# A change to a kernel

A Trainium2 kernel in raw Bass. Each change is traced through the code before it is run; then its result is given, and at the end why.

## The inputs

From the reference program:

~~~python
D_MODEL = 1024
BATCH = 1
SEQ = 512
DEPTH = 2
DEC_BATCH = 8
DEC_SEQ = 8
PAST_LEN = 1024
PAGE_SIZE = 128
HEAD_DIM = 64
POOL_WINDOWS = (2, 4, 8, 16)
POOL_GROUP = D_MODEL // 16
POOL_WIDTH = POOL_GROUP * len(POOL_WINDOWS)
POOL_BUF = max(POOL_WINDOWS) - 1
ATT_WIDTH = 3 * D_MODEL // 8
ATT_HEADS = ATT_WIDTH // HEAD_DIM
DILATED_GROUPS = ((128, 1), (512, 4), (2048, 16))
ATT_BUF = max(w for w, _ in DILATED_GROUPS)
ROPE_DIM = HEAD_DIM // 4
ROPE_THETA = 500000.0
NEG_INF = -1e30
RWKV_WIDTH = 3 * D_MODEL // 8
RWKV_HEADS = RWKV_WIDTH // HEAD_DIM
DECAY_LORA = 64
ICLR_LORA = 64
GATE_LORA = 128
RWKV_PROJ = 3 * RWKV_WIDTH + DECAY_LORA + ICLR_LORA + GATE_LORA
GN_EPS = HEAD_DIM * 1e-5
MIX_WIDTH = POOL_WIDTH + ATT_WIDTH + RWKV_WIDTH
IN_WIDTH = POOL_WIDTH + 3 * ATT_WIDTH + RWKV_PROJ
N_KEYS = 128
N_EXPERTS = N_KEYS * N_KEYS
PEER_HEADS = 8
PEER_TOPK = 16
PEER_QDIM = 256
PEER_BLOCK = 128
RMS_EPS = 1e-6
~~~

The reference program's inputs, by name, type and shape:

~~~text
x_prompt: float32 [1, 512, 1024]
x_sample: float32 [8, 8, 1024]
state_pool: float32 [2, 8, 15, 256]
cache_k: float32 [2, 8, 1024, 6, 64]
cache_v: float32 [2, 8, 1024, 6, 64]
state_shift: float32 [2, 8, 1408]
state_wkv: float32 [2, 8, 6, 64, 64]
norm1_g: float32 [2, 1024]
norm2_g: float32 [2, 1024]
final_g: float32 [1024]
w_in: float32 [2, 1024, 2816]
w_out: float32 [2, 1024, 1024]
pool_w: float32 [2, 4, 64, 64]
pool_scale: float32 [2, 256]
rwkv_mu: float32 [2, 1408]
rwkv_w0: float32 [2, 384]
rwkv_w_up: float32 [2, 64, 384]
rwkv_a0: float32 [2, 384]
rwkv_a_up: float32 [2, 64, 384]
rwkv_g_up: float32 [2, 128, 384]
rwkv_k_k: float32 [2, 384]
rwkv_k_a: float32 [2, 384]
rwkv_r_k: float32 [2, 6, 64]
rwkv_ln_w: float32 [2, 384]
rwkv_ln_b: float32 [2, 384]
peer_wq: float32 [2, 1024, 2048]
peer_subkeys: float32 [2, 8, 2, 128, 128]
peer_u: float32 [2, 16384, 1024]
peer_v: float32 [2, 16384, 1024]
~~~

## The kernel

This version passes the check below. Parts that the changes do not touch are left out, as marked.

~~~python
from contextlib import ExitStack, contextmanager
from collections import namedtuple
import numpy as np
import concourse.bass as bass
from concourse import mybir
F32 = mybir.dt.float32
F32R = mybir.dt.float32r
U32 = mybir.dt.uint32
BF16 = mybir.dt.bfloat16
ALU = mybir.AluOpType
ACT = mybir.ActivationFunctionType
X = mybir.AxisListType.X
P = 128
LAYERS = 2
D = 1024
KD = D // P
TP_, TS_ = 512, 64
T = TP_ + TS_
HALF = T // 2
NT = 5
ROWS = [P, P, P, P, TS_]
REQ, STEPS = 8, 8
PAST = 1024
HD = 64
HEADS = 6
PAIRS = HEADS // 2
RMS_EPS = 1e-6
GN_EPS = HD * 1e-5
POOL_BUF = 15
NEG = -1e30
BQ, BK, BV, BR = 2, 5, 8, 11
# ... lines 32 to 38 stand in the diff
NKEY = 128
CANDIDATES = [(0, 1, 16), (1, 4, 8), (4, 8, 4), (8, 16, 1)]
NCAND = sum((hi - lo) * width for lo, hi, width in CANDIDATES)
NB_Q = 16
TPAD = NT * P
EG = 2
NG = NKEY // EG
UNIT = 64
NU = T // UNIT
# ... lines 48 to 57 left out
def sbuf(nc, name, shape, dt):
    return nc.sbuf_tensor(f"{name}_{next(_serial)}", shape, dt)
def psum(nc, name, shape, dt):
    return nc.psum_tensor(f"{name}_{next(_serial)}", shape, dt)
class Steps:
    def __init__(self, eng, sem):
        self.eng, self.sem, self.n = eng, sem, 0
    def link(self, ins):
        ins.then_inc(self.sem, 1)
        self.n += 1
        self.eng.wait_ge(self.sem, self.n)
@contextmanager
def stage(nc, *names):
    with ExitStack() as ctx:
        sems = namedtuple("Semaphores", names)(*(ctx.enter_context(nc.semaphore(f"{n}_{next(_serial)}")) for n in names))
        with nc.Block() as block:
            yield block, sems
        with nc.Block() as tidy:
            @tidy.sync
            def _(sp):
                for sem in sems:
                    sp.sem_clear(sem)
def load_constants(nc, c):
    with stage(nc, "loaded") as (block, s):
        @block.sync
        def _(sp):
            for n, (dst, src) in enumerate(c):
                sp.dma_start(dst, src).then_inc(s.loaded, 16)
            sp.wait_ge(s.loaded, 16 * len(c))
def norm_transpose(nc, m, gain, head=None):
    with ExitStack() as ctx:
# ... lines 89 to 91 left out
        inv = ctx.enter_context(sbuf(nc, "norm_inv", [P, NT], F32))
        xn = ctx.enter_context(sbuf(nc, "norm_xn", [P, NT, D], F32))
        xg = ctx.enter_context(sbuf(nc, "norm_xg", [P, 2, 4, P], F32))
        ps = ctx.enter_context(psum(nc, "norm_ps", [P, 4, 4, P], F32))
        with stage(nc, "squares", "eps_added", "rooted", "dve_step", "scaled", "turned", "gained", "hi",
                   "lo", "w_in", "w_hi", "u_in") as (block, s):
            if head is not None:
                @block.sync
                def _(sp):
                    sp.dma_start(head.w[:], m.dram.peer_wq[m.l, 0:2].rearrange("b p k c -> p b k c")
                                 ).then_inc(s.w_in, 16)
                    sp.dma_start(m.u_raw0[:], m.dram.peer_uT[m.l, 0]).then_inc(s.u_in, 16)
                    sp.wait_ge(s.u_in, 16)
                @block.gpsimd
                def _(pool):
                    for j in range(2):
                        pool.wait_ge(s.w_hi, j + 1)
                        nc.gpsimd.tensor_tensor(head.w_lo[0][:, j], head.w[:, j], head.w_hi[0][:, j].bitcast(F32),
                                                ALU.subtract)
            @block.scalar
            def _(act):
# ... lines 113 to 120 left out
                for n in range(2 * NT):
                    i, r, k = n // 2, ROWS[n // 2], 4 * (n % 2)
                    act.wait_ge(s.gained, n + 1)
                    nc.scalar.activation(m.x_hi[:, k:k + 4, i * P:i * P + r], xg[:, n % 2, :, 0:r],
                                         ACT.Copy).then_inc(s.hi, 1)
                    if head is not None and n in (2, 5):
                        j = n // 3
                        act.wait_ge(s.w_in, 16)
                        nc.scalar.activation(head.w_hi[0][:, j], head.w[:, j], ACT.Copy).then_inc(s.w_hi, 1)
            @block.vector
            def _(dve):
# ... lines 132 to 147 left out
                for n in range(2 * NT):
                    i, r, k = n // 2, ROWS[n // 2], 4 * (n % 2)
                    dve.wait_ge(s.turned, n + 1)
# ... lines 151 to 159 left out
            def _(pe):
                for n in range(2 * NT):
                    i, r = n // 2, ROWS[n // 2]
                    pe.wait_ge(s.scaled, i + 1)
                    if n >= 4:
                        pe.wait_ge(s.gained, n - 3)
                    for q in range(4):
                        k = 4 * (n % 2) + q
                        ins = nc.tensor.transpose(ps[:, n % 4, q, 0:r], xn[0:r, i, k * P:(k + 1) * P],
                                                  m.ident[0:r, 0:r])
                    ins.then_inc(s.turned, 1)
# ... lines 171 to 174 left out
def project(nc, m, w, blocks, out):
    odd = blocks % 2
    with ExitStack() as ctx:
# ... lines 178 to 180 left out
        ps = ctx.enter_context(psum(nc, "proj_ps", [P, 4, 512], F32))
        with stage(nc, "even_in", "odd_in", "hi", "lo", "made", "copied_lo", "copied_hi") as (block, s):
            landed = (s.even_in, s.odd_in)
            @block.sync
            def _(sp):
                for j in range(2):
                    sp.dma_start(wb[:, j], w[j]).then_inc(landed[j], 16)
                def refill(i, j):
                    sp.wait_ge(s.lo, i * 2 + (j + 1))
                    sp.dma_start(wb[:, j], w[i * 2 + (2 + j)]).then_inc(landed[j], 16)
                with sp.Fori(0, blocks // 2 - 1) as i:
                    for j in range(2):
                        refill(i, j)
                if odd:
                    refill(blocks // 2 - 1, 0)
# ... lines 196 to 214 left out
            def _(act):
# ... lines 216 to 220 left out
                def copy(i, j):
                    act.wait_ge(s.made, i * 4 + (2 * j + 1))
                    nc.scalar.activation(out[:, bass.ds(i * 2 + j, 1), 0:HALF],
                                         ps[:, 2 * j:2 * j + 1, 0:HALF], ACT.Copy).then_inc(s.copied_lo, 1)
# ... lines 225 to 237 left out
            def _(dve):
# ... lines 239 to 242 left out
                def copy(i, j):
                    dve.wait_ge(s.made, i * 4 + (2 * j + 2))
                    nc.vector.tensor_copy(out[:, bass.ds(i * 2 + j, 1), HALF:T],
                                          ps[:, 2 * j + 1:2 * j + 2, 0:HALF]).then_inc(s.copied_hi, 1)
# ... lines 247 to 258 left out
def rotate(nc, m):
    with ExitStack() as ctx:
        tmp = ctx.enter_context(sbuf(nc, "rope_tmp", [P, T], F32))
        ps = ctx.enter_context(psum(nc, "rope_ps", [P, 4, 512], F32))
        vps = ctx.enter_context(psum(nc, "rope_vps", [P, 2, 512], F32))
        with stage(nc, "swapped", "mixed", "dve_step", "v_turned", "v_copied") as (block, s):
# ... lines 265 to 282 left out
            def _(dve):
                st = Steps(dve, s.dve_step)
                for b in range(6):
                    dve.wait_ge(s.swapped, 2 * b + 2)
                    src = ps[:, 2 * (b % 2):2 * (b % 2) + 2, 0:HALF]
# ... lines 288 to 295 left out
            def _(act):
                for i, r in enumerate(ROWS):
                    act.wait_ge(s.v_turned, i + 1)
                    nc.scalar.activation(m.v_tok[0:r, i, :], vps[0:r, i % 2, 0:PAIRS * P], ACT.Copy).then_inc(s.v_copied, 1)
class Pooling:
# ... lines 301 to 303 left out
        def sb(name, shape):
            return ctx.enter_context(sbuf(nc, name, shape, F32))
# ... lines 306 to 310 left out
        self.inv = sb("pool_inv", [P, 2, T])
# ... lines 312 to 330 left out
    def means(self, pool, s):
        nc, m, xp, xs, diff = self.nc, self.m, self.xp, self.xs, self.diff
        st = Steps(pool, s.pool_step)
# ... lines 334 to 342 left out
        for x, sums, other, wd in ((xp, self.sums_p, self.other_p, self.WP), (xs, self.sums_s, self.other_s, self.WS)):
            for a in range(2):
                for o in range(2):
# ... lines 346 to 349 left out
                    done, src, dst = 2, sums[:, a], other[:]
                    while done < win:
# ... lines 352 to 354 left out
                        src, dst = dst, src
# ... lines 356 to 391 left out
            def _(sp):
                sp.dma_start(lc[:], m.dram.count_prompt).then_inc(s.counts_in, 16)
                pooling.load(sp, s)
                sp.dma_start(m.dram.out_k[m.l], m.proj[:, BK:BK + PAIRS, :]).then_inc(s.stored, 16)
                sp.dma_start(m.dram.out_v[m.l], m.proj[:, BV:BV + PAIRS, :]).then_inc(s.stored, 16)
                for b in range(2):
                    sp.dma_start(m.dec_k[:, b], m.dram.cache_kT[m.l, b]).then_inc(s.cache_in, 16)
                    sp.dma_start(m.dec_v[:, b], m.dram.cache_v[m.l, b]).then_inc(s.cache_in, 16)
                pooling.store(sp, s)
                sp.wait_ge(s.stored, 32)
                sp.wait_ge(s.cache_in, 64)
# ... lines 403 to 466 left out
            def _(pool):
                pooling.means(pool, s)
# ... lines 469 to 504 left out
def attend_sample(nc, m):
# ... lines 506 to 508 left out
    H3 = HEADS * HD
# ... lines 510 to 653 left out
def rwkv_prepare(nc, m, r):
    rw = m.proj_rw[:]
    halves = [(c, half, slice(half * HALF, (half + 1) * HALF)) for c in range(PAIRS) for half in range(2)]
    with ExitStack() as ctx:
# ... lines 658 to 668 left out
        ps = ctx.enter_context(psum(nc, "rw_ps", [P, 6, 512], F32))
        with stage(nc, "loaded", "shifted", "stored", "dve_step", "act_step", "gates_in", "w_up", "w_read",
# ... lines 671 to 673 left out
            def _(sp):
                for dst, src in ((shift[:], m.dram.state_shift[m.l]), (mu[:], m.dram.rwkv_mu[m.l]), (vec[:], m.dram.rwkv_vec[m.l]),
                                 (wa_up[:], m.dram.rwkv_wa[m.l]), (g_up[:], m.dram.rwkv_g[m.l])):
                    sp.dma_start(dst, src).then_inc(s.loaded, 16)
                sp.dma_start(r.states[:], m.dram.state_wkv[m.l]).then_inc(s.states_in, 16)
                sp.wait_ge(s.lasts, 2)
                sp.dma_start(m.dram.p_shift[m.l], last_p[:]).then_inc(s.stored, 16)
                sp.dma_start(m.dram.s_shift[m.l], last_s[:]).then_inc(s.stored, 16)
                sp.wait_ge(s.states_in, 16)
                sp.wait_ge(s.stored, 32)
# ... lines 684 to 739 left out
            def _(pool):
                nc.gpsimd.memset(r.state[:], 0.0)
                for c in range(PAIRS):
                    pool.wait_ge(s.lengths, c + 1)
                    nc.gpsimd.tensor_tensor(r.kk[:, c, :], r.kk[:, c, :], sq[:, c, :], ALU.mult).then_inc(s.unit, 1)
            @block.vector
            def _(dve):
# ... lines 747 to 780 left out
                for lo, hi, n, w in ((0, TP_, NCH, CH), (TP_, T, REQ, STEPS)):
                    for c in range(PAIRS):
                        cum = r.cum[:, c, lo:hi].rearrange("p (n w) -> p n w", n=n)
# ... lines 784 to 808 left out
def rwkv_tile(nc, m, r, tile, w, masks, chunks):
    sample = chunks == 0
    t = bass.ds(tile * P, w)
    H3 = HEADS * HD
# ... lines 813 to 816 left out
    with ExitStack() as ctx:
        def sb(name, shape):
            return ctx.enter_context(sbuf(nc, name, shape, F32))
        kr = sb("rt_kr", [P, PAIRS, 2, w])
        ki, bi = sb("rt_ki", [P, PAIRS, w]), sb("rt_bi", [P, PAIRS, w])
        ke, be, vs = sb("rt_ke", [P, PAIRS, w]), sb("rt_be", [P, PAIRS, w]), sb("rt_vs", [P, PAIRS, w])
        dc = sb("rt_dc", [P, PAIRS, REQ])
        tok = sb("rt_tok", [w, 4, H3])
        n_m = sb("rt_n", [w, HEADS, 2, w])
        qb = sb("rt_qb", [w, HEADS, w])
        bq = sb("rt_bq", [w, HEADS, 2, w])
        tt = sb("rt_tt", [w, HEADS, w])
        bv, uv = sb("rt_bv", [w, HEADS, HD]), sb("rt_uv", [w, HEADS, HD])
        wt = sb("rt_wt", [P, PAIRS, w])
# ... lines 831 to 834 left out
        ps = ctx.enter_context(psum(nc, "rt_ps", [P, 8, 512], F32))
# ... lines 836 to 844 left out
        with stage(nc, *names) as (block, s):
            @block.vector
            def _(dve):
# ... lines 848 to 877 left out
                if not sample:
                    for n in range(chunks):
# ... lines 880 to 888 left out
                        dve.wait_ge(s.st_made, n + 1)
                        nc.vector.tensor_tensor(r.state[:], r.state[:],
                                                ps[:, 2, 0:PAIRS * HD].rearrange("p (c i) -> p c i", c=PAIRS),
                                                ALU.add).then_inc(s.st_in, 1)
                        dve.wait_ge(s.st_in, n + 1)
                    dve.wait_ge(s.o_in, chunks)
                else:
                    own = m.own_req[:, :].unsqueeze(2).to_broadcast([w, REQ, HD])
                    def request_u(h):
                        p = h % 2
                        dve.wait_ge(s.u_made, h + 1)
                        if h >= 2:
                            dve.wait_ge(s.st_made, h - 1)
# ... lines 902 to 905 left out
                        nc.vector.tensor_tensor(vx[:, p], tok[:, 3, h * HD:(h + 1) * HD].unsqueeze(1)
                                                .to_broadcast([w, REQ, HD]), own, ALU.mult).then_inc(s.u_in, 1)
# ... lines 908 to 910 left out
                        nc.vector.tensor_reduce(o[:, h, :], ox[:, p].rearrange("p b i -> p i b"), X,
                                                ALU.add).then_inc(s.o_in, 1)
                    def request_state(h):
                        c, q = pos(h)
                        state = r.states[q:q + 64, c, :, :]
                        st.link(nc.vector.tensor_tensor(state, state, dc[q:q + 64, c, :].unsqueeze(2)
                                                        .to_broadcast([64, REQ, HD]), ALU.mult))
                        dve.wait_ge(s.st_made, h + 1)
                        nc.vector.tensor_tensor(state, state,
                                                ps[q:q + 64, 4 * (h % 2) + 2, :].rearrange("p (b i) -> p b i", b=REQ),
                                                ALU.add).then_inc(s.st_in, 1)
# ... lines 922 to 926 left out
                    dve.wait_ge(s.o_in, HEADS)
# ... lines 928 to 930 left out
            def _(act):
                def copy(out, src):
                    return nc.scalar.activation(out, src, ACT.Copy)
                copy(vs[:], r.v[:, :, t]).then_inc(s.v_staged, 1)
                for i in range(4):
                    act.wait_ge(s.turned, i + 1)
                    copy(tok[:, i, :], ps[0:w, 2 + i, 0:H3]).then_inc(s.turned_in, 1)
                for h in range(HEADS):
                    act.wait_ge(s.bv_made, h + 1)
                    copy(bv[:, h, :], ps[0:w, h, 3 * w:3 * w + HD]).then_inc(s.bv_in, 1)
                for k in range(levels):
                    a = slice(0, 2) if k < levels - 1 else slice(1, 2)
                    for h in range(HEADS):
                        act.wait_ge(s.powers, HEADS * k + h + 1)
                        copy(n_m[:, h, a, :], ps[0:w, h, 0:2 * w].rearrange("p (a w) -> p a w", a=2)[:, a, :]
                             ).then_inc(s.powers_in, 1)
                for h in range(ACT_UV):
                    act.wait_ge(s.uv_made, h + 1)
                    move_uv(copy, h).then_inc(s.uv_act, 1)
                for n in range(chunks):
                    q = slice(n * CH, (n + 1) * CH)
                    act.wait_ge(s.o_made, n + 1)
# ... lines 953 to 955 left out
                    ins.then_inc(s.o_in, 1)
            @block.tensor
            def _(pe):
                def gram(h):
                    c, q = pos(h)
                    q = slice(q, q + 64)
                    both = kr[q, c, :, :].rearrange("p a w -> p (a w)")
                    nc.tensor.matmul(ps[0:w, h, 0:2 * w], bi[q, c, :], both, start=True, stop=True)
                    nc.tensor.matmul(ps[0:w, h, 2 * w:4 * w], ki[q, c, :], both, start=True, stop=True)
                    nc.tensor.matmul(ps[0:w, 6 + h % 2, 0:w], kr[q, c, 0, :], bi[q, c, :],
                                     start=True, stop=True).then_inc(s.gram, 1)
                pe.wait_ge(s.staged, 1)
                gram(0)
                gram(1)
                pe.wait_ge(s.staged, 2)
                pe.wait_ge(s.v_staged, 1)
                for i, src in enumerate((kr[:, :, 0, :], ke[:], be[:], vs[:])):
                    for c in range(PAIRS):
                        ins = nc.tensor.transpose(ps[0:w, 2 + i, c * P:(c + 1) * P], src[:, c, :], m.ident[:])
                    ins.then_inc(s.turned, 1)
                for h in range(HEADS):
                    pe.wait_ge(s.gram_in, h + 1)
                    if h + 2 < HEADS:
                        pe.wait_ge(s.turned_in, h + 1)
                        gram(h + 2)
                    else:
                        pe.wait_ge(s.turned_in, 4)
                        for j in (range(HEADS - 1) if h == HEADS - 2 else (HEADS - 1,)):
                            nc.tensor.matmul(ps[0:w, j, 3 * w:3 * w + HD], bq[:, j, 0, :],
                                             tok[:, 3, j * HD:(j + 1) * HD],
                                             start=True, stop=True).then_inc(s.bv_made, 1)
                for k in range(levels):
                    for h in range(HEADS):
                        if k == 0:
                            pe.wait_ge(s.bv_in, h + 1)
                        else:
                            pe.wait_ge(s.added, HEADS * (k - 1) + h + 1)
                        if k < levels - 1:
                            nc.tensor.matmul(ps[0:w, h, 0:w], n_m[:, h, 1, :], n_m[:, h, 0, :], start=True, stop=True)
                        nc.tensor.matmul(ps[0:w, h, w:2 * w], n_m[:, h, 0, :], n_m[:, h, 1, :],
                                         start=True, stop=True).then_inc(s.powers, 1)
                    for h in range(HEADS):
                        pe.wait_ge(s.powers_in, HEADS * k + h + 1)
                        nc.tensor.matmul(ps[0:w, h, 2 * w:3 * w], n_m[:, h, 1, :], tt[:, h, :],
                                         start=True, stop=True).then_inc(s.folded, 1)
                for h in range(HEADS):
                    c, q = pos(h)
                    pe.wait_ge(s.added, HEADS * (levels - 1) + h + 1)
                    nc.tensor.matmul(ps[0:w, h, 64:128], tt[:, h, :], bv[:, h, :], start=True, stop=True)
                    nc.tensor.matmul(ps[q:q + 64, h, 256:256 + w], tok[:, 0, h * HD:(h + 1) * HD], tt[:, h, :],
                                     start=True, stop=True).then_inc(s.uv_made, 1)
                pe.wait_ge(s.uv_act, ACT_UV)
                pe.wait_ge(s.uv_dve, HEADS - ACT_UV)
                if not sample:
                    for n in range(chunks):
                        tc = slice(n * CH, (n + 1) * CH)
                        def by_state(bank, of):
                            for h in range(HEADS):
                                c, q = pos(h)
                                q = slice(q, q + 64)
                                ins = nc.tensor.matmul(ps[tc, bank + h % 2, c * HD:(c + 1) * HD], of(q, c),
                                                       r.state[q, c, :], start=True, stop=True)
                            return ins
                        if n:
                            pe.wait_ge(s.st_in, n)
                        by_state(0, lambda q, c: wt[q, c, tc]).then_inc(s.u_made, 1)
                        by_state(4, lambda q, c: kr[q, c, 1, tc]).then_inc(s.o_made, 1)
                        pe.wait_ge(s.u_in, n + 1)
# ... lines 1024 to 1030 left out
                        ins.then_inc(s.st_made, 1)
                else:
                    def by_states(h):
                        c, q = pos(h)
                        q, p = slice(q, q + 64), 4 * (h % 2)
                        if h >= 2:
                            pe.wait_ge(s.o_in, h - 1)
                        state = r.states[q, c, :, :].rearrange("p b i -> p (b i)")
                        nc.tensor.matmul(ps[0:w, p, :], wt[q, c, :], state, start=True, stop=True)
                        nc.tensor.matmul(ps[0:w, p + 1, :], kr[q, c, 1, :], state, start=True,
                                         stop=True).then_inc(s.u_made, 1)
                    by_states(0)
                    for h in range(HEADS):
                        c, q = pos(h)
                        q, p = slice(q, q + 64), h % 2
                        if h + 1 < HEADS:
                            by_states(h + 1)
                        pe.wait_ge(s.u_in, h + 1)
                        if h >= 2:
                            pe.wait_ge(s.st_in, h - 1)
                        nc.tensor.matmul(ps[q, 4 * p + 2, :], tok[:, 1, h * HD:(h + 1) * HD],
                                         vx[:, p].rearrange("p b i -> p (b i)"), start=True, stop=False)
                        nc.tensor.matmul(ps[q, 4 * p + 2, :], tok[:, 2, h * HD:(h + 1) * HD],
                                         ux[:, p].rearrange("p b i -> p (b i)"), start=False,
                                         stop=True).then_inc(s.st_made, 1)
                    pe.wait_ge(s.o_in, HEADS)
                for h in range(HEADS):
                    out = ps[0:w, 3, h * HD:(h + 1) * HD]
                    nc.tensor.matmul(out, qb[:, h, :], u[:, h, :], start=True, stop=False)
# ... lines 1060 to 1065 stand in the diff
        osq = ctx.enter_context(sbuf(nc, "ro_sq", [P, NHT, HD], F32))
        stat = ctx.enter_context(sbuf(nc, "ro_stat", [P, 4, NHT], F32))
        ps = ctx.enter_context(psum(nc, "ro_ps", [P, PAIRS, 2, 512], F32))
        o = r.o[:].rearrange("p n (h i) -> p (n h) i", h=HEADS)
        wide = lambda n: stat[:, n, :].unsqueeze(2).to_broadcast([P, NHT, HD])
        with stage(nc, "stored", "centred", "squared", "varied", "rooted", "normed", "back", "scaled",
                   "dve_step") as (block, s):
            @block.sync
            def _(sp):
                sp.dma_start(m.dram.p_wkv[m.l], r.state[:]).then_inc(s.stored, 16)
                sp.dma_start(m.dram.s_wkv[m.l], r.states[:]).then_inc(s.stored, 16)
                sp.wait_ge(s.stored, 32)
            @block.vector
            def _(dve):
                st = Steps(dve, s.dve_step)
                st.link(nc.vector.tensor_reduce(stat[:, 0, :], o, X, ALU.add))
                st.link(nc.vector.tensor_scalar(stat[:, 0, :], stat[:, 0, :], -1.0 / HD, None, ALU.mult))
                nc.vector.tensor_tensor(o, o, wide(0), ALU.add).then_inc(s.centred, 1)
                dve.wait_ge(s.squared, 1)
                st.link(nc.vector.tensor_reduce(stat[:, 1, :], osq[:], X, ALU.add))
# ... lines 1086 to 1088 left out
                st.link(nc.vector.reciprocal(stat[:, 3, :], stat[:, 2, :]))
                nc.vector.tensor_tensor(o, o, wide(3), ALU.mult).then_inc(s.normed, 1)
# ... lines 1091 to 1096 left out
            def _(act):
# ... lines 1098 to 1101 left out
                for c in range(PAIRS):
                    act.wait_ge(s.back, c + 1)
                    for part, t in ((0, slice(0, TP_)), (1, slice(TP_, T))):
# ... lines 1105 to 1108 left out
            def _(pe):
                pe.wait_ge(s.normed, 1)
                for c in range(PAIRS):
                    for i, rows in enumerate(ROWS):
                        ins = nc.tensor.transpose(ps[:, c, i // 4, (i % 4) * P:(i % 4) * P + rows],
                                                  r.o[0:rows, i, c * P:(c + 1) * P], m.ident[0:rows, 0:rows])
                    ins.then_inc(s.back, 1)
def rwkv(nc, m):
    with ExitStack() as ctx:
        def sb(name, shape):
            return ctx.enter_context(sbuf(nc, name, shape, F32))
        r = Parts()
        r.r, r.k, r.v, r.kk, r.b, r.g, r.bonus = (sb("rwkv_" + n, [P, PAIRS, T])
                                                  for n in ("r", "k", "v", "kk", "b", "g", "bonus"))
        r.ld, r.cum, r.prev, r.inv, r.end = (sb("rwkv_" + n, [P, PAIRS, T])
                                             for n in ("ld", "cum", "prev", "inv", "end"))
        r.state = sb("rwkv_state", [P, PAIRS, HD])
        r.states = sb("rwkv_states", [P, PAIRS, REQ, HD])
        r.o = sb("rwkv_o", [P, NT, HEADS * HD])
# ... lines 1128 to 1134 stand in the diff
    with ExitStack() as ctx:
        w = ctx.enter_context(sbuf(nc, "out_w", [P, KD, D], F32))
        w_hi = ctx.enter_context(sbuf(nc, "out_w_hi", [P, KD, D], F32R))
        w_lo = ctx.enter_context(sbuf(nc, "out_w_lo", [P, KD, D], F32R))
        x_hi = ctx.enter_context(sbuf(nc, "out_x_hi", [P, KD, T], F32R))
        x_lo = ctx.enter_context(sbuf(nc, "out_x_lo", [P, KD, T], F32R))
        ps = ctx.enter_context(psum(nc, "out_ps", [P, 8, 512], F32))
        with stage(nc, "loaded0", "loaded1", "hi", "lo", "made", "added") as (block, s):
            loaded = (s.loaded0, s.loaded1)
            @block.sync
            def _(sp):
                for n in range(2):
                    q = slice(4 * n, 4 * n + 4)
                    sp.dma_start(w[:, q], m.dram.w_out[m.l, :, q]).then_inc(loaded[n], 16)
            @block.scalar
            def _(act):
                for k in range(KD):
                    nc.scalar.activation(x_hi[:, k], m.mixed[:, k], ACT.Copy)
                    act.wait_ge(loaded[k // 4], 16)
                    nc.scalar.activation(w_hi[:, k], w[:, k], ACT.Copy).then_inc(s.hi, 1)
            @block.tensor
            def _(pe):
                def products(n, k):
                    i, half, rows = n // 2, n % 2, ROWS[n // 2]
# ... lines 1159 to 1167 left out
                for n in range(8, 2 * NT):
                    pe.wait_ge(s.added, n - 7)
# ... lines 1170 to 1173 left out
            def _(dve):
# ... lines 1175 to 1179 left out
                for n in range(2 * NT):
                    i, half, rows = n // 2, n % 2, ROWS[n // 2]
                    dve.wait_ge(s.made, n + 1)
                    hh = m.h[0:rows, i, half * 512:(half + 1) * 512]
                    nc.vector.tensor_tensor(hh, hh, ps[0:rows, n % 8, :], ALU.add).then_inc(s.added, 1)
# ... lines 1185 to 1203 left out
    for lo, hi, width in CANDIDATES:
        n = (hi - lo) * width
        ins = nc.vector.tensor_tensor(
            r.cand[:, :, at:at + n].rearrange("p i (a b) -> p i a b", b=width),
            r.top[:, :, 0, lo:hi].unsqueeze(3).to_broadcast([P, NT, hi - lo, width]),
            r.top[:, :, 1, 0:width].unsqueeze(2).to_broadcast([P, NT, hi - lo, width]), ALU.add)
# ... lines 1210 to 1233 left out
        ins = nc.vector.tensor_tensor(r.eq[:, n], r.slot[:, n].unsqueeze(1).to_broadcast([P, TOPK, NT * TOPK]),
                                      r.slots[:], ALU.is_equal)
    return ins
def route(nc, m, r, i1T, i2T, gT):
    with ExitStack() as ctx:
        def sb(name, shape, dt=F32):
            return ctx.enter_context(sbuf(nc, name, shape, dt))
# ... lines 1241 to 1265 left out
        def bank(i):
# ... lines 1267 to 1272 left out
        with stage(nc, *names) as (block, s):
            h_stored = (s.h_stored0, s.h_stored1)
            @block.sync
            def _(sp):
                def load_u(f):
                    sp.wait_ge(s.ul, f)
                    sp.dma_start(m.u_raw0[:], m.dram.peer_uT[m.l, f]).then_inc(s.u_in, 16)
# ... lines 1280 to 1452 left out
            def _(dve):
                L = Steps(dve, s.dve_step).link
# ... lines 1455 to 1500 left out
        ps = ctx.enter_context(psum(nc, "g_ps", [P, 4, TB, P], F32))
# ... lines 1502 to 1647 left out
def experts(nc, m):
    NR = NG - EARLY
    with ExitStack() as ctx:
        def sb(name, shape, dt=F32):
            return ctx.enter_context(sbuf(nc, name, shape, dt))
# ... lines 1653 to 1665 left out
        with stage(nc, *names) as (block, s):
            u_in, v_in, g_in = (s.u_in0, s.u_in1), (s.v_in0, s.v_in1), (s.g_in0, s.g_in1)
# ... lines 1668 to 1802 left out
            def _(dve):
# ... lines 1804 to 1811 left out
                def add(g, ns, late=False):
                    for n in ns:
# ... lines 1814 to 1816 left out
                        nc.vector.tensor_tensor(a, a, o[:, :, 0:HALF], ALU.add).then_inc(s.added, 1)
# ... lines 1818 to 1865 left out
        ps = op[:, :, :, :].rearrange("p a b c -> p (a b) c")
        with stage(nc, "turned", "added") as (block, s):
            @block.tensor
            def _(pe):
                for n in range(2 * NT):
                    i, rows = n // 2, ROWS[n // 2]
                    if n >= 4:
                        pe.wait_ge(s.added, n - 3)
                    for q in range(4):
                        ins = nc.tensor.transpose(ps[0:rows, n % 4, q * P:(q + 1) * P],
                                                  acc[:, 4 * (n % 2) + q, i * P:i * P + rows], m.ident[:])
                    ins.then_inc(s.turned, 1)
            @block.vector
            def _(dve):
                for n in range(2 * NT):
                    i, rows = n // 2, ROWS[n // 2]
                    dve.wait_ge(s.turned, n + 1)
                    hh = m.h[0:rows, i, (n % 2) * 512:(n % 2 + 1) * 512]
                    nc.vector.tensor_tensor(hh, hh, ps[0:rows, n % 4, :], ALU.add).then_inc(s.added, 1)
# ... lines 1885 to 1892 left out
            def _(sp):
                sp.dma_start(g[:], m.dram.final_g).then_inc(s.loaded, 16)
                for i, r in enumerate(ROWS):
                    sp.wait_ge(s.done, i + 1)
                    sp.dma_start(m.dram.y[i * P:i * P + r, :], y[0:r, i, :]).then_inc(s.stored, 16)
                sp.wait_ge(s.stored, 16 * NT)
            @block.scalar
            def _(act):
                for i, r in enumerate(ROWS):
                    nc.scalar.activation(junk[0:r, :], m.h[0:r, i, :], ACT.Square,
                                         accum_out=st_[0:r, 0, i:i + 1]).then_inc(s.squares, 1)
                    act.wait_ge(s.squares, i + 1)
                for i, r in enumerate(ROWS):
                    act.wait_ge(s.eps_added, i + 1)
                    nc.scalar.activation(st_[0:r, 1, i:i + 1], st_[0:r, 0, i:i + 1], ACT.Sqrt).then_inc(s.rooted, 1)
# ... lines 1908 to 1920 left out
def program(nc, d):
    m = Parts()
    m.dram = namedtuple("Dram", sorted(d))(*(d[n] for n in sorted(d)))
    m.early_h = nc.dram_tensor("early_h", (EARLY, P, EG * T), F32, kind="Internal").ap()
    with ExitStack() as ctx:
        def sb(name, shape):
            return ctx.enter_context(sbuf(nc, name, shape, F32))
        m.h = sb("h", [P, NT, D])
        m.ident, m.iota = sb("ident", [P, P]), sb("iota", [P, P])
        m.g1, m.g2 = sb("g1", [P, KD]), sb("g2", [P, KD])
        with stage(nc, "loaded") as (block, s):
            @block.sync
            def _(sp):
                loads = [(m.h[:, 0:4, :], m.dram.x_prompt), (m.h[0:TS_, 4, :], m.dram.x_sample),
                         (m.ident[:], m.dram.c_ident), (m.iota[:], m.dram.c_iota)]
                for dst, src in loads:
                    sp.dma_start(dst, src).then_inc(s.loaded, 16)
                sp.wait_ge(s.loaded, 16 * len(loads))
        with nc.Fori(0, LAYERS) as l:
            m.l = l
            with ExitStack() as mixer:
                def mb(name, shape):
                    return mixer.enter_context(sbuf(nc, name, shape, F32))
                m.mixed = mb("mixed", [P, KD, T])
                m.pair_ones = mb("pair_ones", [P, P])
# ... lines 1946 to 1951 stand in the diff
                    m.proj_rw = pb.enter_context(sbuf(nc, "proj_rw", [P, NB_RW, T], F32))
                    with ExitStack() as pa:
                        m.proj = pa.enter_context(sbuf(nc, "proj", [P, BR, T], F32))
                        m.v_tok = pa.enter_context(sbuf(nc, "v_tok", [P, NT, HEADS * HD], F32))
                        with ExitStack() as rp:
# ... lines 1957 to 1963 stand in the diff
                            with ExitStack() as px:
                                m.x_hi, m.x_lo = (px.enter_context(sbuf(nc, n, [P, KD, T], F32R))
                                                  for n in ("x_hi", "x_lo"))
                                norm_transpose(nc, m, m.g1)
                                project(nc, m, m.dram.w_in[m.l, BR:NB_IN], NB_RW, m.proj_rw)
                                project(nc, m, m.dram.w_in[m.l, 0:BR], BR, m.proj)
                            rotate(nc, m)
                        with ExitStack() as pc:
                            m.dec_k = pc.enter_context(sbuf(nc, "dec_k", [P, 2, PAIRS, PAST], F32))
# ... lines 1973 to 1977 left out
            with ExitStack() as peer:
                m.x_hi, m.x_lo = (peer.enter_context(sbuf(nc, n, [P, KD, T], F32R)) for n in ("x_hi", "x_lo"))
                def peer_sb(name, shape, dt, ctx=peer):
                    return ctx.enter_context(sbuf(nc, name, shape, dt))
                m.u_raw0 = peer_sb("ex_u", [P, KD, EG * P], F32)
                m.u_hi, m.u_lo = ([peer_sb("ex_u" + n, [P, KD, EG * P], F32R) for _ in range(2)] for n in "hl")
                with ExitStack() as pi:
                    i1T, i2T, gT = (peer_sb(n, [P, TPAD], F32, pi) for n in ("i1T", "i2T", "gT"))
                    with ExitStack() as pr:
# ... lines 1987 to 1994 left out
def _constants():
# ... lines 1996 to 2015 left out
    half = HD // 8
    inv = (np.float32(500000.0) ** (-np.arange(half, dtype=np.float32) * np.float32(2.0) / np.float32(2 * half)))
# ... lines 2018 to 2044 left out
def _layouts(i):
    i = {k: np.asarray(v) for k, v in i.items()}
    L = LAYERS
# ... lines 2048 to 2052 left out
    blocks = lambda w: cc(w.reshape(L, KD, P, -1, P).transpose(0, 3, 2, 1, 4))
# ... lines 2054 to 2088 left out
    for n, shape in _OUTS.items():
# ... lines 2090 to 2092 left out
def _returned(o):
    L = LAYERS
    tok = lambda a: a.transpose(0, 3, 2, 1).reshape(L, T, HEADS, HD)
# ... lines 2096 to 2115 left out
~~~

## The check

Each version is built for the chip and then run in the instruction-level simulator with its race detector on. The run must end, and the outputs must be finite and agree with the reference within bounds. A version can fail by a data race, a semaphore race, a deadlock, NaN or inf, wrong values, a read of memory that it has not written, or a refusal by the build. The simulator fills memory that was never written with NaN and refuses most reads of bytes that still belong to an earlier tile.

## Change 1, to the kernel above

~~~diff
--- before.py
+++ after.py
@@ -32,7 +32,7 @@
 NB_IN = 22
 NB_RW = NB_IN - BR
 W0, A0, KK, KA, RK, GN_W, GN_B = range(7)
-CH = 32
+CH = 64
 NCH = TP_ // CH
 DECAY = float(np.exp(-0.5))
 PH, TOPK = 8, 16
@@ -1060,6 +1060,232 @@
                     ins = nc.tensor.matmul(out, bq[:, h, 1, :], tok[:, 3, h * HD:(h + 1) * HD],
                                            start=False, stop=True)
                 ins.then_inc(s.intra, 1)
+def rwkv_prompt_tile(nc, m, r, tile):
+    t = bass.ds(tile * P, P)
+    H3 = HEADS * HD
+    NC = P // CH
+    LEVELS = CH.bit_length() - 2
+    with ExitStack() as ctx:
+        def sb(name, shape):
+            return ctx.enter_context(sbuf(nc, name, shape, F32))
+        kr = sb("rp_kr", [P, PAIRS, 2, P])
+        ki, bi = sb("rp_ki", [P, PAIRS, P]), sb("rp_bi", [P, PAIRS, P])
+        ke, be, vs = sb("rp_ke", [P, PAIRS, P]), sb("rp_be", [P, PAIRS, P]), sb("rp_vs", [P, PAIRS, P])
+        dc = sb("rp_dc", [P, PAIRS, NC])
+        tok = sb("rp_tok", [P, 4, H3])
+        n_m = sb("rp_n", [P, 2, PAIRS, 2, CH])
+        qb, bq = sb("rp_qb", [P, 2, PAIRS, CH]), sb("rp_bq", [P, 2, PAIRS, 2, CH])
+        tt = sb("rp_tt", [P, 2, PAIRS, CH])
+        bv, uv, u = (sb("rp_" + n, [P, 2, PAIRS, HD]) for n in ("bv", "uv", "u"))
+        wt = sb("rp_wt", [P, PAIRS, P])
+        o = r.o[:, bass.ds(tile, 1), :].rearrange("p x (c a i) -> p (x a) c i", a=2, c=PAIRS)
+        ps = ctx.enter_context(psum(nc, "rp_ps", [P, 8, 512], F32))
+        mask = m.chunk_masks
+        rows = [slice(n * CH, (n + 1) * CH) for n in range(NC)]
+        half = [slice(64 * a, 64 * a + 64) for a in range(2)]
+        def blocks(bank, width):
+            return ps[:, bank:bank + 2, 0:PAIRS * width].rearrange("p a (c w) -> p a c w", c=PAIRS)
+        def wide(x):
+            return x.unsqueeze(1).unsqueeze(1).to_broadcast([P, 2, PAIRS, CH])
+        with stage(nc, "staged", "v_staged", "gram", "n_made", "tt_made", "bq_made", "turned", "turned_in", "powers",
+                   "powers_in", "folded", "added", "bv_made", "bv_in", "uv_made", "wt_made", "uv_in", "wt_in",
+                   "u_made", "state_read", "u_in", "st_made", "st_in", "o_made", "o_in", "dve_step") as (block, s):
+            @block.vector
+            def _(dve):
+                st = Steps(dve, s.dve_step)
+                nc.vector.tensor_tensor(kr[:, :, 0, :], r.kk[:, :, t], r.prev[:, :, t], ALU.mult)
+                nc.vector.tensor_tensor(kr[:, :, 1, :], r.r[:, :, t], r.cum[:, :, t], ALU.mult)
+                nc.vector.tensor_tensor(bi[:], r.b[:, :, t], r.inv[:, :, t], ALU.mult).then_inc(s.staged, 1)
+                nc.vector.tensor_tensor(ki[:], r.k[:, :, t], r.inv[:, :, t], ALU.mult).then_inc(s.staged, 1)
+                nc.vector.tensor_tensor(ke[:], r.k[:, :, t], r.end[:, :, t], ALU.mult)
+                nc.vector.scalar_tensor_tensor(out=be[:], in0=r.b[:, :, t], scalar=-1.0, in1=r.end[:, :, t],
+                                               op0=ALU.mult, op1=ALU.mult).then_inc(s.staged, 1)
+                first = blocks(0, 2 * CH)
+                dve.wait_ge(s.gram, 1)
+                nc.vector.tensor_tensor(n_m[:, :, :, 0, :], first[:, :, :, 0:CH], wide(mask[:, 2]), ALU.mult)
+                nc.vector.tensor_tensor(qb[:], first[:, :, :, CH:2 * CH], wide(mask[:, 3]), ALU.mult)
+                dve.wait_ge(s.gram, 2)
+                nc.vector.tensor_tensor(n_m[:, :, :, 1, :], blocks(4, CH), wide(mask[:, 4]), ALU.mult).then_inc(s.n_made, 1)
+                dve.wait_ge(s.n_made, 1)
+                nc.vector.tensor_tensor(tt[:], n_m[:, :, :, 0, :], wide(m.chunk_ident[:]), ALU.add).then_inc(s.tt_made, 1)
+                dve.wait_ge(s.gram, 3)
+                for a in range(2):
+                    ins = nc.vector.tensor_tensor(
+                        bq[:, a], ps[:, 2 + a, 0:PAIRS * 2 * CH].rearrange("p (c b w) -> p c b w", c=PAIRS, b=2),
+                        mask[:, 0:2].unsqueeze(1).to_broadcast([P, PAIRS, 2, CH]), ALU.mult)
+                ins.then_inc(s.bq_made, 1)
+                dve.wait_ge(s.tt_made, 1)
+                for c in range(PAIRS):
+                    nc.vector.tensor_copy(dc[:, c, :].unsqueeze(2),
+                                          r.cum[:, c, t].rearrange("p (n w) -> p n w", w=CH)[:, :, CH - 1:CH])
+                for k in range(LEVELS):
+                    for a in range(2):
+                        dve.wait_ge(s.folded, 2 * k + a + 1)
+                        nc.vector.tensor_tensor(tt[:, a], tt[:, a],
+                                                ps[:, 2 + a, 0:PAIRS * CH].rearrange("p (c w) -> p c w", c=PAIRS),
+                                                ALU.add).then_inc(s.added, 1)
+                dve.wait_ge(s.wt_made, 1)
+                for n in range(NC):
+                    ins = nc.vector.tensor_copy(wt[:, :, rows[n]],
+                                                ps[:, 5 + 2 * n, 0:PAIRS * CH].rearrange("p (c w) -> p c w", c=PAIRS))
+                ins.then_inc(s.wt_in, 1)
+                dve.wait_ge(s.uv_in, 1)
+                for n in range(NC):
+                    q = rows[n]
+                    dve.wait_ge(s.u_made, n + 1)
+                    nc.vector.tensor_tensor(u[q], uv[q], blocks(0, HD)[q], ALU.add).then_inc(s.u_in, 1)
+                    dve.wait_ge(s.state_read, n + 1)
+                    st.link(nc.vector.tensor_tensor(r.state[:], r.state[:],
+                                                    dc[:, :, n:n + 1].to_broadcast([P, PAIRS, HD]), ALU.mult))
+                    dve.wait_ge(s.st_made, n + 1)
+                    nc.vector.tensor_tensor(r.state[:], r.state[:],
+                                            ps[:, 6, 0:PAIRS * HD].rearrange("p (c i) -> p c i", c=PAIRS),
+                                            ALU.add).then_inc(s.st_in, 1)
+                    dve.wait_ge(s.st_in, n + 1)
+            @block.scalar
+            def _(act):
+                def copy(out, src):
+                    return nc.scalar.activation(out, src, ACT.Copy)
+                copy(vs[:], r.v[:, :, t]).then_inc(s.v_staged, 1)
+                for i in range(4):
+                    act.wait_ge(s.turned, i + 1)
+                    copy(tok[:, i, :], ps[:, 6 + i % 2, 0:H3]).then_inc(s.turned_in, 1)
+                def power(k, a):
+                    act.wait_ge(s.powers, 2 * k + a + 1)
+                    b = slice(0, 2) if k < LEVELS - 1 else slice(1, 2)
+                    copy(n_m[:, a, :, b, :], ps[:, a, 0:PAIRS * 2 * CH].rearrange("p (c b w) -> p c b w", c=PAIRS, b=2)
+                         [:, :, b, :]).then_inc(s.powers_in, 1)
+                power(0, 0)
+                power(0, 1)
+                act.wait_ge(s.bv_made, 1)
+                copy(bv[:].rearrange("p a c i -> p (a c i)"), ps[:, 6, 0:H3]).then_inc(s.bv_in, 1)
+                for k in range(1, LEVELS):
+                    for a in range(2):
+                        power(k, a)
+                act.wait_ge(s.uv_made, 1)
+                copy(uv[:].rearrange("p a c i -> p (a c i)"), ps[:, 4, 0:H3]).then_inc(s.uv_in, 1)
+                for n in range(NC):
+                    q = rows[n]
+                    act.wait_ge(s.o_made, n + 1)
+                    copy(o[q], blocks(2, HD)[q]).then_inc(s.o_in, 1)
+            @block.tensor
+            def _(pe):
+                def gram(bank, left, right, width):
+                    for c in range(PAIRS):
+                        for n in range(NC):
+                            for a in range(2):
+                                ins = nc.tensor.matmul(ps[rows[n], bank + a, c * width:(c + 1) * width],
+                                                       left(half[a], c, rows[n]), right(half[a], c, rows[n]),
+                                                       start=True, stop=True)
+                    ins.then_inc(s.gram, 1)
+                both = lambda q, c, w: kr[q, c, :, w]
+                pe.wait_ge(s.staged, 1)
+                gram(0, lambda q, c, w: bi[q, c, w], both, 2 * CH)
+                gram(4, lambda q, c, w: kr[q, c, 0, w], lambda q, c, w: bi[q, c, w], CH)
+                pe.wait_ge(s.staged, 2)
+                gram(2, lambda q, c, w: ki[q, c, w], both, 2 * CH)
+                pe.wait_ge(s.staged, 3)
+                pe.wait_ge(s.v_staged, 1)
+                for i, src in enumerate((kr[:, :, 0, :], ke[:], be[:], vs[:])):
+                    if i >= 2:
+                        pe.wait_ge(s.turned_in, i - 1)
+                    for c in range(PAIRS):
+                        ins = nc.tensor.transpose(ps[:, 6 + i % 2, c * P:(c + 1) * P], src[:, c, :], m.ident[:])
+                    ins.then_inc(s.turned, 1)
+                def square(k, a):
+                    if k == 0:
+                        pe.wait_ge(s.n_made, 1)
+                    else:
+                        pe.wait_ge(s.powers_in, 2 * (k - 1) + a + 1)
+                    for c in range(PAIRS):
+                        for b in range(2):
+                            if k == LEVELS - 1 and b == 0:
+                                continue
+                            for n in range(NC):
+                                q = rows[n]
+                                ins = nc.tensor.matmul(ps[q, a, (2 * c + b) * CH:(2 * c + b + 1) * CH],
+                                                       n_m[q, a, c, 1 - b, :], n_m[q, a, c, b, :], start=True, stop=True)
+                    ins.then_inc(s.powers, 1)
+                def fold(k, a):
+                    pe.wait_ge(s.powers_in, 2 * k + a + 1)
+                    if k == 0:
+                        pe.wait_ge(s.tt_made, 1)
+                        pe.wait_ge(s.bq_made, 1)
+                    else:
+                        pe.wait_ge(s.added, 2 * (k - 1) + a + 1)
+                    for c in range(PAIRS):
+                        for n in range(NC):
+                            q = rows[n]
+                            ins = nc.tensor.matmul(ps[q, 2 + a, c * CH:(c + 1) * CH], n_m[q, a, c, 1, :], tt[q, a, c, :],
+                                                   start=True, stop=True)
+                    ins.then_inc(s.folded, 1)
+                for k in range(LEVELS):
+                    square(k, 0)
+                    if k:
+                        fold(k - 1, 1)
+                    square(k, 1)
+                    if k == 0:
+                        pe.wait_ge(s.turned_in, 4)
+                        pe.wait_ge(s.bq_made, 1)
+                        for a in range(2):
+                            for c in range(PAIRS):
+                                h = 2 * c + a
+                                for q in rows:
+                                    ins = nc.tensor.matmul(ps[q, 6, (a * PAIRS + c) * HD:(a * PAIRS + c + 1) * HD],
+                                                           bq[q, a, c, 0, :], tok[q, 3, h * HD:(h + 1) * HD],
+                                                           start=True, stop=True)
+                        ins.then_inc(s.bv_made, 1)
+                    fold(k, 0)
+                fold(LEVELS - 1, 1)
+                pe.wait_ge(s.added, 2 * LEVELS)
+                for c in range(PAIRS):
+                    for a in range(2):
+                        h = 2 * c + a
+                        for n in range(NC):
+                            q = rows[n]
+                            ins = nc.tensor.matmul(ps[half[a], 5 + 2 * n, c * CH:(c + 1) * CH],
+                                                   tok[q, 0, h * HD:(h + 1) * HD], tt[q, a, c, :], start=True, stop=True)
+                ins.then_inc(s.wt_made, 1)
+                pe.wait_ge(s.bv_in, 1)
+                for a in range(2):
+                    for c in range(PAIRS):
+                        for q in rows:
+                            ins = nc.tensor.matmul(ps[q, 4, (a * PAIRS + c) * HD:(a * PAIRS + c + 1) * HD],
+                                                   tt[q, a, c, :], bv[q, a, c, :], start=True, stop=True)
+                ins.then_inc(s.uv_made, 1)
+                pe.wait_ge(s.wt_in, 1)
+                for n in range(NC):
+                    q = rows[n]
+                    def by_state(bank, left, last):
+                        for c in range(PAIRS):
+                            for a in range(2):
+                                ins = nc.tensor.matmul(ps[q, bank + a, c * HD:(c + 1) * HD], left(half[a], c),
+                                                       r.state[half[a], c, :], start=True, stop=last)
+                        return ins
+                    if n:
+                        pe.wait_ge(s.st_in, n)
+                    by_state(0, lambda p, c: wt[p, c, q], True).then_inc(s.u_made, 1)
+                    if n:
+                        pe.wait_ge(s.o_in, n)
+                    by_state(2, lambda p, c: kr[p, c, 1, q], False).then_inc(s.state_read, 1)
+                    pe.wait_ge(s.u_in, n + 1)
+                    for c in range(PAIRS):
+                        for a in range(2):
+                            h = 2 * c + a
+                            out = ps[half[a], 6, c * HD:(c + 1) * HD]
+                            nc.tensor.matmul(out, tok[q, 1, h * HD:(h + 1) * HD], tok[q, 3, h * HD:(h + 1) * HD],
+                                             start=True, stop=False)
+                            ins = nc.tensor.matmul(out, tok[q, 2, h * HD:(h + 1) * HD], u[q, a, c, :],
+                                                   start=False, stop=True)
+                    ins.then_inc(s.st_made, 1)
+                    for c in range(PAIRS):
+                        for a in range(2):
+                            h = 2 * c + a
+                            out = ps[q, 2 + a, c * HD:(c + 1) * HD]
+                            nc.tensor.matmul(out, qb[q, a, c, :], u[q, a, c, :], start=False, stop=False)
+                            ins = nc.tensor.matmul(out, bq[q, a, c, 1, :], tok[q, 3, h * HD:(h + 1) * HD],
+                                                   start=False, stop=True)
+                    ins.then_inc(s.o_made, 1)
 def rwkv_out(nc, m, r):
     NHT = NT * HEADS
     with ExitStack() as ctx:
@@ -1128,7 +1354,7 @@
         r.vec = sb("rwkv_vec", [P, 7, PAIRS])
         rwkv_prepare(nc, m, r)
         with nc.Fori(0, TP_ // P) as i:
-            rwkv_tile(nc, m, r, i, P, m.masks_prompt, P // CH)
+            rwkv_prompt_tile(nc, m, r, i)
         rwkv_tile(nc, m, r, TP_ // P, TS_, m.masks_sample, 0)
         rwkv_out(nc, m, r)
 def mix_out(nc, m):
@@ -1946,6 +2172,7 @@
                 m.chunk_reset = mb("chunk_reset", [P, T])
                 mk = mb("masks", [P, 2, 5, P])
                 m.own_req = mb("own_req", [TS_, REQ])
+                m.chunk_masks, m.chunk_ident = mb("chunk_masks", [P, 5, CH]), mb("chunk_ident", [P, CH])
                 m.masks_prompt = (mk[:, 0, 0:2], mk[:, 0, 2:4], mk[:, 0, 4])
                 m.masks_sample = (mk[:, 1, 0:2], mk[:, 1, 2:4], mk[:, 1, 4])
                 with ExitStack() as pb:
@@ -1957,7 +2184,9 @@
                             m.rope_cos = rp.enter_context(sbuf(nc, "rope_cos", [P, T], F32))
                             m.rope_sin = rp.enter_context(sbuf(nc, "rope_sin", [P, T], F32))
                             m.rope_swap = rp.enter_context(sbuf(nc, "rope_swap", [P, P], F32))
-                            load_constants(nc, [(m.pair_ones[:], m.dram.c_pair_ones), (m.chunk_reset[:], m.dram.c_chunk_reset),
+                            chunks = [slice(n * CH, (n + 1) * CH) for n in range(P // CH)]
+                            load_constants(nc, [(m.chunk_masks[q], m.dram.c_masks[q, 0, :, q]) for q in chunks] +
+                                           [(m.chunk_ident[q], m.dram.c_ident[q, q]) for q in chunks] + [(m.pair_ones[:], m.dram.c_pair_ones), (m.chunk_reset[:], m.dram.c_chunk_reset),
                                                 (mk[:], m.dram.c_masks), (m.own_req[:], m.dram.c_own_req),
                                                 (m.rope_cos[:], m.dram.c_cos), (m.rope_sin[:], m.dram.c_sin),
                                                 (m.rope_swap[:], m.dram.c_swap), (m.g1[:], m.dram.norm1_g[l]), (m.g2[:], m.dram.norm2_g[l])])
~~~

### Trace

1. The hunks in order.
   - `CH = 32` becomes 64, so `NCH` goes from 16 to 8.
   - New `rwkv_prompt_tile`: SBUF tiles `rp_*`, PSUM `rp_ps` `[P, 8, 512]` (all 8 banks), 26 semaphores, DVE, ACT and PE streams. `NC = 2`, `LEVELS = 7 - 2 = 5`.
   - `rwkv` calls it for tiles 0 to 3. The sample tile keeps `rwkv_tile`.
   - New constants `chunk_masks` `[P, 5, 64]` and `chunk_ident` `[P, 64]`.
   - `load_constants` gains two mask loads and two identity loads.

2. CH and the arithmetic. Does a chunk of 64 need more squarings? `tt` starts as I+N. Folds multiply in N^2, N^4, N^8, N^16 and N^32, which is five folds and equals `LEVELS`, so the series reaches N^63. The decay bound is exp(-0.5) = 0.6065 per step; over 64 steps that is about e^38.8, near 7e16, finite in fp32. Masked entries are finite times zero. Closed.

3. Constants. `m.chunk_masks[q]` is filled for q = 0:64 and 64:128 from `c_masks[q, 0, :, q]`, shape `[64, 5, 64]` on both sides. `chunk_ident[q]` comes from `c_ident[q, q]`. All 128 partitions are written under these names before the tile runs, and the wait is `16 * len(c)` over the longer list. Closed.

4. Gram. `left(half[a], ...)` contracts on partitions 64a to 64a+63 and writes `ps[rows[n], bank + a]`. The row tile chooses the bank, so two row tiles never share a bank here. Columns for width 128 reach 384 of 512. DVE reads banks 0/1 after gram 1, banks 4/5 after gram 2, banks 2/3 after gram 3, while PE has moved on to other banks. Closed.

5. Transposes. i = 0..3 use banks 6, 7, 6, 7. i = 2 waits `turned_in` 1 and i = 3 waits 2. Each `H3` is 384 columns. `bv` enters bank 6 after `turned_in` 4. Closed.

6. First use of `n_m`, k = 0. DVE writes `n_m[:, :, :, 0, :]`, then `qb`, then `n_m[:, :, :, 1, :]` with `.then_inc(s.n_made, 1)`. It then waits `n_made` 1 and issues `nc.vector.tensor_tensor(tt[:], n_m[:, :, :, 0, :], wide(m.chunk_ident[:]), ALU.add).then_inc(s.tt_made, 1)`, which reads the b = 0 half of `n_m` for both a.
   PE `square(0, 0)` waits only `pe.wait_ge(s.n_made, 1)`, runs its matmuls and raises `powers` to 1. ACT `power(0, 0)` waits `powers` 1, takes `b = slice(0, 2)` because 0 < 4, and writes `n_m[:, 0, :, 0:2, :]`. That includes the a = 0 half of the bytes the `tt` addition reads.
   Question: what orders the DVE read before the ACT write?

7. Candidates for that order. The ACT stream before `power(0, 0)` waits on `turned` 1 to 4. PE raised those after `staged` 3 and `v_staged`, both older than `tt_made`. PE before `square(0, 0)` waited `staged`, `v_staged`, `turned_in` 1 and 2, and `n_made` 1. All DVE increments among these come before the `tt` addition is issued. The first PE wait on `tt_made` is in `fold(0, 0)`: `pe.wait_ge(s.tt_made, 1)`, which follows both squares. `power(0, 0)` needs only `powers` 1. `power(0, 1)` needs `powers` 2, also before that fold, and writes the a = 1 half that the same addition reads. So the write-after-read pair is unordered, twice. The twelve matmuls usually give DVE a head start, but that is timing, not a semaphore edge. The Trainium skill overview says engines run in parallel and synchronise only through semaphores. Finding: a data race on `rp_n` in the first prompt tile.

8. Later powers. `power(1, 0)` overwrites `n_m[:, 0]` after `powers` 3. PE order is `square(1, 0)` after `fold(0, 0)`, so the fold's read is done. `power(1, 1)` follows `square(1, 1)`, after `fold(0, 1)`. At k = 4 only b = 1 is computed and copied, `powers` 10 being the last. `fold(4, 1)` waits `powers_in` 10 and `added` 8. The counts agree. Closed.

9. Banks after the loop. `wt` writes banks 5 and 7 by n, with row tile n fixed to its bank. `uv` writes bank 4 after bank 4's reader passed `n_made`. `by_state(0)` enters banks 0/1 after `powers_in` 10. Bank 6 for the state follows `bv_in`. DVE scales `r.state` only after `state_read`. Closed.

10. Output accumulation. `by_state(2, ..., False)` issues for c = 0, 1, 2 a matmul with `start=True, stop=False` into `ps[q, 2 + a, c * HD:(c + 1) * HD]`. For a = 0 three groups are open at once in bank 2 on the same two quadrants. The skill's PSUM page says a `first_mm` clears the written bits of the whole 2 KiB bank on the quadrants touched. The c = 1 start clears c = 0's bits, and c = 2 clears c = 1's. Afterwards `nc.tensor.matmul(out, qb[q, a, c, :], u[q, a, c, :], start=False, stop=False)` finds clear bits for c = 0 and 1 and overwrites, dropping the state term. Only c = 2 adds.

11. Size of that effect. In tile 0, n = 0 the state is the memset zero, so nothing is lost. From n = 1 on `r.state` is non-zero, so four of six heads lose the carried state in `r.o`. This is a second fault.

12. Row tiles in the same place: `by_state(2)` uses row tile a, the later `qb` matmul row tile n, and both write bank 2 + a on the quadrants of q. The `u_in` wait follows from `u_made`, older than `by_state(2)`, so no semaphore separates them when a differs from n. The skill warns against different row tiles in one bank at once. Only the bank 6 matmuls stand between, so this is a further possible conflict.

13. Ranking. The unordered `tt` read against the ACT write of `n_m` comes first in the first tile and is missing on every schedule as an edge. The cleared written bits give wrong values, but later in the program. A race detector that tracks semaphore order should stop the run first with a data race.

Verdict before the run: it fails with a data race (chance of passing: 8 in 100).

### Result

The version failed with a data race.

~~~text
RaceCondition: Single-core race (core 0)
WRITE(rp_n_194) without proper synchronization with prior op READ(rp_n_194) which is DVE instruction #349, but this WRITE is only synchronized with DVE instructions through #348.
Prior Instruction I-3069 : DVE TensorTensor wait:S[n_made_206]>=1 out=[dt.float32@rp_tt_197_set:[[384, 128], [1, 384]]] in=[dt.float32@rp_n_194_set:[[768, 128], [128, 6], [1, 64]], dt.float32@chunk_ident_12_set:[[64, 128], [0, 2], [0, 3], [1, 64]]] op=AluOpType.add  update:S[tt_made_207]++1
Current Instruction I-3153 : ACT Activation wait:S[powers_211]>=1 out=[dt.float32@rp_n_194_set:[[768, 128], [1, 384]]] in=[dt.float32@rp_ps_202_set:[[4096, 128], [1, 384]], 0, 1, 0] func=ActivationFunctionType.Copy  update:S[powers_in_212]++1
~~~

## Trying a fix

Steps 6 and 7 found this: DVE #349 (I-3069) reads `rp_n_194`, while ACT I-3153 is ordered only through #348, the `n_made` instruction. `square` must take `tt_made` before `powers`. Steps 10 and 12 name two further faults in bank `2 + a`, mended here too.

~~~diff
--- before.py
+++ after.py
@@ -1195,5 +1195,5 @@
                 def square(k, a):
                     if k == 0:
-                        pe.wait_ge(s.n_made, 1)
+                        pe.wait_ge(s.tt_made, 1)
                     else:
                         pe.wait_ge(s.powers_in, 2 * (k - 1) + a + 1)
@@ -1261,5 +1261,5 @@
                             for a in range(2):
                                 ins = nc.tensor.matmul(ps[q, bank + a, c * HD:(c + 1) * HD], left(half[a], c),
-                                                       r.state[half[a], c, :], start=True, stop=last)
+                                                       r.state[half[a], c, :], start=last or c == 0, stop=last)
                         return ins
                     if n:
@@ -1279,4 +1279,5 @@
                                                    start=False, stop=True)
                     ins.then_inc(s.st_made, 1)
+                    pe.wait_ge(s.state_read, n + 1)
                     for c in range(PAIRS):
                         for a in range(2):
~~~

`tt_made` follows DVE's own wait on `n_made`, so `powers` now carries both to ACT for each `a`. In each output bank only `c == 0` clears the written bits; the other columns find them clear, overwrite, and later add. The `state_read` wait is already satisfiable and separates the row tiles. Remaining risks are the simulator's treatment of a group opened without `start`, fp32 error over 64-step chunks and left-out constants; they look moderate. Chance of passing: 80 in 100.

The patched version stopped with an error in the simulator.

~~~text
RuntimeError: I-3519: start=False matmul into rp_ps_202 outside an open accumulation group in that PSUM bank (none started, already stopped, or the data belongs to another group): missing start=True?
~~~

### A second try, on top of the first

The first fault is gone: the race on `rp_n` is not reported. The first try's mend of the second fault fell short. I-3519 is a `start=False` matmul into `rp_ps_202`. The likely one is `by_state(2, ...)` at c = 1: its columns in bank `2 + a` belong to no group, since only c = 0 opened one. Giving every c its own `start=True` brings back the clearing of step 10. So each group must open and close before the next opens in its bank. Closing all three terms per c there would put row tiles a and n side by side and delay `state_read`. Instead the state term closes alone in bank `2 + a`, and the `qb` and `bq` terms form closed groups in bank `4 + a`, free after `uv_in` and `wt_in`. ACT copies the first; DVE adds the second, with one PSUM input.

~~~diff
--- before.py
+++ after.py
@@ -1143,4 +1143,7 @@
                                             ALU.add).then_inc(s.st_in, 1)
                     dve.wait_ge(s.st_in, n + 1)
+                    dve.wait_ge(s.o_made, n + 1)
+                    dve.wait_ge(s.o_in, n + 1)
+                    st.link(nc.vector.tensor_tensor(o[q], o[q], blocks(4, HD)[q], ALU.add))
             @block.scalar
             def _(act):
@@ -1167,5 +1170,5 @@
                 for n in range(NC):
                     q = rows[n]
-                    act.wait_ge(s.o_made, n + 1)
+                    act.wait_ge(s.state_read, n + 1)
                     copy(o[q], blocks(2, HD)[q]).then_inc(s.o_in, 1)
             @block.tensor
@@ -1261,5 +1264,5 @@
                             for a in range(2):
                                 ins = nc.tensor.matmul(ps[q, bank + a, c * HD:(c + 1) * HD], left(half[a], c),
-                                                       r.state[half[a], c, :], start=last or c == 0, stop=last)
+                                                       r.state[half[a], c, :], start=True, stop=last)
                         return ins
                     if n:
@@ -1268,5 +1271,5 @@
                     if n:
                         pe.wait_ge(s.o_in, n)
-                    by_state(2, lambda p, c: kr[p, c, 1, q], False).then_inc(s.state_read, 1)
+                    by_state(2, lambda p, c: kr[p, c, 1, q], True).then_inc(s.state_read, 1)
                     pe.wait_ge(s.u_in, n + 1)
                     for c in range(PAIRS):
@@ -1279,10 +1282,9 @@
                                                    start=False, stop=True)
                     ins.then_inc(s.st_made, 1)
-                    pe.wait_ge(s.state_read, n + 1)
                     for c in range(PAIRS):
                         for a in range(2):
                             h = 2 * c + a
-                            out = ps[q, 2 + a, c * HD:(c + 1) * HD]
-                            nc.tensor.matmul(out, qb[q, a, c, :], u[q, a, c, :], start=False, stop=False)
+                            out = ps[q, 4 + a, c * HD:(c + 1) * HD]
+                            nc.tensor.matmul(out, qb[q, a, c, :], u[q, a, c, :], start=True, stop=False)
                             ins = nc.tensor.matmul(out, bq[q, a, c, 1, :], tok[q, 3, h * HD:(h + 1) * HD],
                                                    start=False, stop=True)
~~~

Every group now starts and stops before the next one opens in its bank. `o_in` orders the ACT write before the DVE addition, `o_made` the sums, and `u_in` 2 follows the first addition before PE returns to banks 4 and 5. No new cycle of waits appears: PE needs only `st_in`, `o_in` and `u_in`. Remaining risks are a DVE write at the register-held tile offset, left-out constants and fp32 error; they weigh little. Chance of passing: 85 in 100.

The patched version passed the check.

The pass confirms the mends together; the patched version was not run on a chip. They cure the faults: `tt_made` orders the race, and the output's terms use separate banks. The cost is a DVE addition and its waits before the next `u`. The last cause may misplace I-3519, whose operands the message does not print: more likely it is `qb` at c = 1, after `bq` at c = 0 had `stop=True` ("already stopped"). Its "must" is too strong: one group per bank, stopped last, also suits the message.

## Why change 1 failed

The deciding rule is that engines run in parallel and are ordered only by semaphores (the Trainium skill overview). A chip has no other protection: late DVE reads could take the squared matrix. Whether timing hits this is not run.

In the passing kernel's `rwkv_tile`, PE waits `bv_in`, and so `gram_in`, before `powers`; whether `gram_in` follows its `tt` read stands on left-out lines.

For the second fault the rule is the PSUM page's: a start clears the written bits of the whole bank on the quadrants it touches, so partial sums left open there are later overwritten. The old kernel's output starts `out` with the `qb` matmul, with no earlier state term held open. The simulator adds a check that a matmul without a start falls in an open group. By the page, one start on the first matmul in the bank and disjoint columns also keep the sums right, so the first try's mend of this fault was refused by that check and not by the rule of the written bits.

The trace in hindsight. The forecast before the first run was right: steps 6 and 7 decided it. That result settles only the `rp_n` race for `power(0, 0)`; the `power(0, 1)` case is not named by the message.

Steps 10 and 11 named a second fault, the cleared written bits in banks 2 and 3. The failing run stopped before it could show, and the first try met a group refusal, not wrong values. The patched version does not have it: the state term closes in bank `2 + a`, and the `qb` and `bq` terms close in bank `4 + a`. That split also removes step 12's possible row-tile conflict. Neither fault was run alone.

To carry over. When a new stage squares a matrix in place on another engine, check that the overwrite is ordered, directly or through another engine, after every reader of the old matrix, including one issued after the semaphore that released the squaring.
